# A change to a kernel

A Trainium2 kernel in Tile. Each change is traced through the code before it is run; then its result is given, and at the end why.

## The reference

~~~python
import jax, jax.numpy as jnp
from jax import lax
import numpy as np
D_MODEL = 1024
BATCH = 1
SEQ = 512
DEPTH = 2
EPS = 1e-6
CONV_WIDTH = 3
A_HEADS = 8
A_HEAD_DIM = 64
A_WIDTH = A_HEADS * A_HEAD_DIM
POOL_WINDOWS = (2, 4, 8, 16)
B_GROUPS = len(POOL_WINDOWS)
B_GROUP_DIM = 128
B_WIDTH = B_GROUPS * B_GROUP_DIM
EVEN_IN = 3 * A_WIDTH + B_WIDTH
EVEN_MIX = A_WIDTH + B_WIDTH
CHUNK = 128
C_HEADS = 8
C_HEAD_DIM = 128
C_WIDTH = C_HEADS * C_HEAD_DIM
D_FF = 2816
N_EVEN = (DEPTH + 1) // 2
N_ODD = DEPTH // 2
kernel_name = "hybrid_conv_pool_sgu_trunk"
def rms_norm(x, g):
    x32 = x.astype(jnp.float32)
    y = x32 * lax.rsqrt(jnp.mean(x32 * x32, axis=-1, keepdims=True) + EPS)
    return y.astype(x.dtype) * g
def causal_dwconv3(x, w):
    s = x.shape[1]
    xp = jnp.pad(x, ((0, 0), (CONV_WIDTH - 1, 0), (0, 0)))
    y = xp[:, 0:s] * w[0]
    for k in range(1, CONV_WIDTH):
        y = y + xp[:, k:k + s] * w[k]
    return y
def short_gated_conv(gate_b, gate_c, val, conv_w):
    return gate_b * causal_dwconv3(gate_c * val, conv_w)
def multiscale_pool(z, w_pool, pool_scale):
    b, s, _ = z.shape
    z32 = z.astype(jnp.float32).reshape(b, s, B_GROUPS, B_GROUP_DIM)
    cs = jnp.cumsum(z32, axis=1)
    pos = jnp.arange(1, s + 1, dtype=jnp.float32)[None, :, None]
    outs = []
    for g, w in enumerate(POOL_WINDOWS):
        csg = cs[:, :, g]
        shifted = jnp.pad(csg, ((0, 0), (w, 0), (0, 0)))[:, :s]
        count = jnp.minimum(pos, jnp.float32(w))
        outs.append((csg - shifted) / count - z32[:, :, g])
    pooled = jnp.stack(outs, axis=2).astype(z.dtype)
    mixed = jnp.einsum('bsgc,gcd->bsgd', pooled, w_pool)
    return mixed.reshape(b, s, B_WIDTH) * pool_scale
def chunked_spatial_gating(u, v, sgu_norm, w_spatial, b_spatial):
    b, s, _ = u.shape
    n = s // CHUNK
    vn = rms_norm(v, sgu_norm).reshape(b, n, CHUNK, C_HEADS, C_HEAD_DIM)
    mask = jnp.tril(jnp.ones((CHUNK, CHUNK), dtype=w_spatial.dtype))
    ws = w_spatial * mask
    gate = jnp.einsum('hts,bnshc->bnthc', ws, vn) + b_spatial.T[None, None, :, :, None]
    return u * gate.reshape(b, s, C_WIDTH)
def gated_conv_ffn(x, w_gate, w_up, conv_w, conv_b, w_down):
    g = jnp.einsum('bsd,df->bsf', x, w_gate)
    g = causal_dwconv3(g, conv_w) + conv_b
    up = jnp.einsum('bsd,df->bsf', x, w_up)
    return jnp.einsum('bsf,fd->bsd', jax.nn.silu(g) * up, w_down)
def setup_inputs(seed: int = 0) -> dict:
    key = jax.random.key(seed)
    ks = jax.random.split(key, 20)
    f32 = jnp.float32
    nrm = lambda k, shape, s: jax.random.normal(k, shape, f32) * s
    return {
        "x": nrm(ks[0], (BATCH, SEQ, D_MODEL), 1.0),
        "norm_mix": 1.0 + nrm(ks[1], (DEPTH, D_MODEL), 0.05),
        "norm_ffn": 1.0 + nrm(ks[2], (DEPTH, D_MODEL), 0.05),
        "final_norm": 1.0 + nrm(ks[3], (D_MODEL,), 0.05),
        "w_in_even": nrm(ks[4], (N_EVEN, D_MODEL, EVEN_IN), D_MODEL ** -0.5),
        "conv_a": nrm(ks[5], (N_EVEN, CONV_WIDTH, A_WIDTH), CONV_WIDTH ** -0.5),
        "w_pool": nrm(ks[6], (N_EVEN, B_GROUPS, B_GROUP_DIM, B_GROUP_DIM), B_GROUP_DIM ** -0.5),
        "pool_scale": 1.0 + nrm(ks[7], (N_EVEN, B_WIDTH), 0.1),
        "w_out_even": nrm(ks[8], (N_EVEN, EVEN_MIX, D_MODEL), EVEN_MIX ** -0.5),
        "w_in_odd": nrm(ks[9], (N_ODD, D_MODEL, 2 * C_WIDTH), D_MODEL ** -0.5),
        "sgu_norm": 1.0 + nrm(ks[10], (N_ODD, C_WIDTH), 0.05),
        "w_spatial": nrm(ks[11], (N_ODD, C_HEADS, CHUNK, CHUNK), CHUNK ** -0.5),
        "b_spatial": 1.0 + nrm(ks[12], (N_ODD, C_HEADS, CHUNK), 0.05),
        "w_out_odd": nrm(ks[13], (N_ODD, C_WIDTH, D_MODEL), C_WIDTH ** -0.5),
        "w_ffn_gate": nrm(ks[14], (DEPTH, D_MODEL, D_FF), D_MODEL ** -0.5),
        "w_ffn_up": nrm(ks[15], (DEPTH, D_MODEL, D_FF), D_MODEL ** -0.5),
        "conv_ffn": nrm(ks[16], (DEPTH, CONV_WIDTH, D_FF), CONV_WIDTH ** -0.5),
        "b_conv_ffn": nrm(ks[17], (DEPTH, D_FF), 0.02),
        "w_ffn_down": nrm(ks[18], (DEPTH, D_FF, D_MODEL), D_FF ** -0.5),
    }
def reference(x, norm_mix, norm_ffn, final_norm, w_in_even, conv_a, w_pool, pool_scale,
              w_out_even, w_in_odd, sgu_norm, w_spatial, b_spatial, w_out_odd,
              w_ffn_gate, w_ffn_up, conv_ffn, b_conv_ffn, w_ffn_down):
    h = x
    for layer in range(DEPTH):
        xn = rms_norm(h, norm_mix[layer])
        if layer % 2 == 0:
            i = layer // 2
            proj = jnp.einsum('bsd,de->bse', xn, w_in_even[i])
            a_b = proj[..., 0:A_WIDTH]
            a_c = proj[..., A_WIDTH:2 * A_WIDTH]
            a_v = proj[..., 2 * A_WIDTH:3 * A_WIDTH]
            z_b = proj[..., 3 * A_WIDTH:]
            y_a = short_gated_conv(a_b, a_c, a_v, conv_a[i])
            y_b = multiscale_pool(z_b, w_pool[i], pool_scale[i])
            mix = jnp.concatenate([y_a, y_b], axis=-1)
            h = h + jnp.einsum('bse,ed->bsd', mix, w_out_even[i])
        else:
            i = layer // 2
            proj = jax.nn.gelu(jnp.einsum('bsd,de->bse', xn, w_in_odd[i]), approximate=False)
            u = proj[..., :C_WIDTH]
            v = proj[..., C_WIDTH:]
            mix = chunked_spatial_gating(u, v, sgu_norm[i], w_spatial[i], b_spatial[i])
            h = h + jnp.einsum('bse,ed->bsd', mix, w_out_odd[i])
        hn = rms_norm(h, norm_ffn[layer])
        h = h + gated_conv_ffn(hn, w_ffn_gate[layer], w_ffn_up[layer], conv_ffn[layer],
                               b_conv_ffn[layer], w_ffn_down[layer])
    return rms_norm(h, final_norm)
_drawn_inputs = setup_inputs
def setup_inputs(seed=0):
    import zlib
    import numpy as np
    out = dict(_drawn_inputs(seed))
    spreads = {}
    factors = {'sgu_norm': 4.152, 'b_spatial': 2.868, 'b_conv_ffn': 5.152}
    for name, (base, spread) in spreads.items():
        noise = np.random.default_rng([zlib.crc32(name.encode()), seed]).standard_normal(out[name].shape)
        drawn = base * np.exp(spread * noise) if base else spread * noise
        out[name] = __import__('jax').numpy.asarray(drawn.astype(out[name].dtype))
    for name, factor in factors.items():
        out[name] = (out[name] * factor).astype(out[name].dtype)
    return out
~~~

## The kernel

This version passes the check below. Parts that the changes do not touch are left out, as marked.

~~~python
from contextlib import ExitStack
import concourse.bass as bass
import concourse.tile as tile
from concourse import mybir
from concourse._compat import with_exitstack
from concourse.masks import make_identity
F32 = mybir.dt.float32
F32R = mybir.dt.float32r
BF16 = mybir.dt.bfloat16
AF = mybir.ActivationFunctionType
ALU = mybir.AluOpType
PSUM = bass.MemoryType.PSUM
P = 128
D = 1024
S = 512
NK = D // P
# ... lines 17 to 21 left out
PAD = 16
WARM = 8
LINE = 64
@with_exitstack
def tile_trunk(ctx: ExitStack, tc: tile.TileContext, x, norm_mix, norm_ffn, final_norm,
# ... lines 27 to 32 left out
    cp = ctx.enter_context(tc.tile_pool(name="cp", bufs=1))
    wp = ctx.enter_context(tc.tile_pool(name="wp", bufs=1))
    tp = ctx.enter_context(tc.tile_pool(name="tp", bufs=2))
    ps_mm = ctx.enter_context(tc.tile_pool(name="ps_mm", bufs=7, space=PSUM))
    ps_aux = ctx.enter_context(tc.tile_pool(name="ps_aux", bufs=1, space=PSUM))
    def mm_bank(name):
        return ps_mm.tile([P, 512], F32, tag="mm", name=name)
    def aux_bank(name):
        return ps_aux.tile([P, 512], F32, tag="aux", name=name)
    idle = tp.tile([P, 512], BF16, tag="rstd", name="idle")
# ... lines 43 to 48 left out
    small = cp.tile([P, LINE], F32, name="small")
# ... lines 50 to 56 left out
    def params1():
        return params("1", [
            ("mix", rows_of(norm_mix[1]), NK), ("bsp", b_spatial[0], NK),
            ("ffn", rows_of(norm_ffn[1]), NK), ("cf", conv_rows(conv_ffn[1]), 3 * NF),
            ("bf", rows_of(b_conv_ffn[1]), NF)])
    inorder = tc.keep_in_program_order
    eps = small[:, 1:2]
    nc.gpsimd.memset(eps, EPS)
    inv_pos = small[:, PAD : 2 * PAD]
    for t in range(PAD):
        nc.gpsimd.memset(inv_pos[:, t : t + 1], 1.0 / (t + 1))
    def params(layer, rows_, queue=nc.sync):
        rows = sum(n for _, _, n in rows_)
        pk = cp.tile([P, P], F32, tag="pk", bufs=1, name=f"pk{layer}")
        at, views = 0, {}
        for key, ap, n in rows_:
            queue.dma_start(pk[at : at + n, :], ap)
            views[key] = at
            at += n
        ps = aux_bank(f"prm_ps{layer}")
# ... lines 77 to 84 stand in the diff
    def conv_rows(ap):
        return ap.rearrange("w (r p) -> (w r) p", p=P)
    def fetch(src, a, b, name):
        raw = wp.tile([P, a, b], F32, tag="raw", bufs=4, name=f"raw_{name}")
        nc.sync.dma_start(raw, src)
        return raw, a, b, name
    def weights(src, a, b, name):
        return parts(*fetch(src, a, b, name))
    def summed(raw, a, b, name):
        hi = wp.tile([P, a, b], F32R, tag="whi", bufs=6, name=f"whi_{name}")
        lo = wp.tile([P, a, b], F32R, tag="wlo", bufs=6, name=f"wlo_{name}")
        nc.scalar.activation(lo, raw, AF.Copy, scale=-1.0)
        nc.gpsimd.dma_start(lo, raw, accum_op=ALU.add)
        nc.scalar.activation(hi, raw, AF.Copy)
        return hi, lo
    def parts(raw, a, b, name):
        hi = wp.tile([P, a, b], F32R, tag="whi", bufs=6, name=f"whi_{name}")
        lo = wp.tile([P, a, b], F32R, tag="wlo", bufs=6, name=f"wlo_{name}")
        nc.scalar.activation(hi, raw, AF.Copy)
        nc.vector.tensor_tensor(lo, raw, hi.bitcast(F32), ALU.subtract)
        return hi, lo
    def mm3(ps, lhs, rhs, start, stop, order=lambda ins: ins):
        order(nc.tensor.matmul(ps, lhs[0], rhs[0], start=start, stop=False))
        nc.tensor.matmul(ps, lhs[0], rhs[1], start=False, stop=False)
        nc.tensor.matmul(ps, lhs[1], rhs[0], start=False, stop=stop)
    def group(name, outs, ks, lhs, rhs, tail, on_done, before=None, at_end=None,
              between=None):
        banks = {}
# ... lines 113 to 115 left out
        at = -1
        for i, j in order:
            if i > at and before is not None:
                before(ks[i])
            at = max(at, i)
# ... lines 121 to 141 left out
    hg = [cp.tile([P, 2, S], F32R, name=f"hg{k}") for k in range(NK)]
    hg = [(t[:, 0], t[:, 1], t) for t in hg]
    def hg_k(k):
        return hg[k][:2]
    class Norm:
        def __init__(self, name, gain, apart=False):
            self.name, self.gain, self.n, self.apart = name, gain, 0, apart
            self.ssq = tp.tile([P, S], F32, tag="ssq", bufs=1, name=f"ssq_{name}")
        def add(self, k):
            g = self.gain(k)
            nc.scalar.activation(hg[k][0], h[k], AF.Copy, scale=g)
            nc.vector.scalar_tensor_tensor(hg[k][1], h[k], g, hg[k][0].bitcast(F32),
                                           op0=ALU.mult, op1=ALU.subtract)
            self.square(k)
        def square(self, k, order=lambda ins: ins):
# ... lines 157 to 159 left out
                self.last = tp.tile([P, S], F32, tag="rstd", name=f"last_{self.name}")
                order(nc.scalar.activation(self.last, h[k], AF.Square))
            else:
                sq = tp.tile([P, S], F32, tag="sq", name=f"sq_{self.name}{k}")
# ... lines 164 to 178 left out
            r = tp.tile([P, S], F32, tag="rstd", name=f"rstd_{self.name}")
# ... lines 180 to 187 left out
    def work(key, n, name):
        if n == S:
            return tp.tile([P, S], F32, tag="sq", name=f"{key}_{name}")
        return tp.tile([P, LINE], F32, tag=key, bufs=1, name=f"{key}_{name}")[:, :n]
# ... lines 192 to 202 left out
    def inv_sqrt_cols(ss, n, name):
        r = tp.tile([P, LINE], F32, tag="rc", name=f"rc_{name}")[:, :n]
        inv_sqrt(r, ss, n, name)
        return r
    def split(pool, src, name, scale=1.0, tag="a", bufs=None):
        hi = pool.tile([P, S], F32R, tag=f"{tag}hi", bufs=bufs, name=f"{name}_hi")
        lo = pool.tile([P, S], F32R, tag=f"{tag}lo", bufs=bufs, name=f"{name}_lo")
        nc.scalar.activation(hi, src, AF.Copy, scale=scale)
        if isinstance(scale, float):
            nc.vector.tensor_tensor(lo, src, hi.bitcast(F32), ALU.subtract)
        else:
            nc.vector.scalar_tensor_tensor(lo, src, scale, hi.bitcast(F32),
# ... lines 215 to 221 stand in the diff
    ROW = S + PAD
    rows3 = cp.tile([P, NPADDED * ROW + PAD], F32, name="rows3")
    padded = [rows3[:, i * ROW : i * ROW + S + 2] for i in range(NPADDED)]
    for t in padded:
        nc.gpsimd.memset(t[:, 0:2], 0.0)
    turn = [0]
    def padded_tile():
        turn[0] += 1
        return padded[turn[0] % NPADDED]
    def project(name, w, acts, ks, norm, before=None):
        for gi in range(2):
            c0 = gi * 512
            chunks = {}
            for i in range(0, len(ks), 2):
                k0 = min(ks[i], ks[i + 1])
                hi, lo = weights(
                    w[k0 * P : (k0 + 2) * P, c0 : c0 + 512].rearrange("(k p) c -> p k c", p=P),
                    2, 512, f"{name}_{gi}_{k0}")
                chunks[k0], chunks[k0 + 1] = (hi, lo, 0), (hi, lo, 1)
            def lhs(k, j):
                hi, lo, n = chunks[k]
                cs = slice(j * P, (j + 1) * P)
                return hi[:, n, cs], lo[:, n, cs]
            def done(j, ps):
                k = gi * 4 + j
                nc.vector.tensor_tensor(h[k], ps, h[k], ALU.add)
                if norm is not None:
                    norm.add(k)
# ... lines 250 to 260 stand in the diff
                 between=None):
# ... lines 262 to 268 stand in the diff
        def wt_wide(k, j):
            return chunks[k]
        def tokens(k, j):
            cs = slice(j * P, (j + 1) * P)
            return hg[k][0][:, cs], hg[k][1][:, cs]
        if lhs_is_weight:
            group(name, range(4), list(range(NK)), wt, lambda k, j: hg_k(k), tail, on_done, before,
                  between=between)
        else:
            group(name, range(4), list(range(NK)), tokens, wt_wide, tail, on_done, before)
    def mixer0():
        nonlocal prm0
        w = w_in_even[0]
        with tc.tile_pool(name="m0", bufs=1) as mp:
            prm_mix = params("mix", [("mix", rows_of(norm_mix[0]), NK)], nc.scalar)
            norm = Norm("m0", lambda k: prm_mix("mix", k), apart=True)
# ... lines 285 to 294 left out
            raws = {}
            for k, n in ((0, 1), (1, 1), (2, 2), (4, 2)):
                load(k, n)
            def turn(k):
# ... lines 299 to 301 left out
                if k in raws:
                    raw, a, b, name = raws.pop(k)
# ... lines 304 to 308 left out
                g, src = prm_mix("mix", k), ps if k == 0 else h[k]
                def copy():
                    inorder(nc.vector.tensor_copy(h[k], ps))
# ... lines 312 to 320 left out
                def low():
                    inorder(nc.vector.scalar_tensor_tensor(
                        hg[k][1], src, g, hg[k][0].bitcast(F32), op0=ALU.mult, op1=ALU.subtract))
                for step in ((w_high, w_low, high, low, copy), (copy, high, low, w_high, w_low),
                             (w_high, copy, high, w_low, low))[min(k, 2)]:
                    step()
# ... lines 327 to 330 left out
            def ahead(k):
                if k == 0:
                    turn(0)
                elif k + 1 < NK:
                    turn(k + 1)
            W = S + PAD
            mix = {}
# ... lines 338 to 345 stand in the diff
                if g == 0:
                    norm.rstd_tokens()
                elif g == 2:
                    rstd[0] = norm.rstd_spread()
                    z_pool(0)
                    z_pool(1)
                z_copy(g, ps)
                if g > 1:
                    z_pool(g)
            def z_pool(g):
                win, z = WINDOWS[g], zs[g]
# ... lines 357 to 417 stand in the diff
        return {(key, half): fetch(
            (w_ffn_gate if key == "g" else w_ffn_up)[layer][half * 512 : (half + 1) * 512, cs]
            .rearrange("(k p) c -> p k c", p=P), 4, 256, f"{key}{layer}_{f}_{half}")
            for key, half in order}
    class Ffn:
        def __init__(self, layer, prm, norm, ap, sums, kept=()):
            self.layer, self.prm, self.ap, self.acts = layer, prm, ap, {}
            self.norm, self.sums = norm, sums
            self.t23, self.t41 = {}, {}
            self.rows, self.kept = {}, kept
            self.added, self.last_add = {}, None
        def conv(self, t, ft):
            ap, prm, n = self.ap, self.prm, f"{self.layer}_{ft}"
            c = tp.tile([P, S], F32, tag="sq", name=f"c{n}")
            nc.scalar.activation(c, t[:, 0:S], AF.Copy, scale=prm("cf", ft))
# ... lines 433 to 436 left out
        def silu(self, c, ft):
            f = ft - ft % 2
            if f not in self.rows:
                self.rows[f] = self.ap.tile([P, 2, S], F32, tag="s",
# ... lines 441 to 445 left out
        def act(self, ft, s):
            if ft == NF - 2 and self.kept:
                both = wp.tile([P, 2, S], F32R, tag="sum", bufs=3, name="a_last")
# ... lines 449 to 455 left out
        def pair_weights(self, f, order, by_dma=""):
            ch = {}
            for key, half in order:
                name = f"{key}{self.layer}_{f}_{half}"
                raw = wp.tile([P, 4, 2 * P], F32, tag="raw", bufs=4, name=f"raw_{name}")
# ... lines 461 to 467 left out
        def direct(self, f, normed, sets, ch, before=lambda i, j: None):
            layer = self.layer
            banks = {}
# ... lines 471 to 497 left out
        def normalize(self, kp):
            n, r = f"{self.layer}_{kp}", self.r
            x = wp.tile([P, 2, S], F32, tag="sum", bufs=3, name=f"x{n}")
# ... lines 501 to 503 left out
            def halves(dst, src):
                nc.scalar.activation(dst[0], src, AF.Copy)
                nc.vector.tensor_tensor(dst[1], src, dst[0].bitcast(F32), ALU.subtract)
            halves(hg[kp], x[:, 0, :])
            halves(hg[kp + NP], x[:, 1, :])
            b11, b12 = x[:, 0, :HALF], x[:, 0, HALF:]
            b21, b22 = x[:, 1, :HALF], x[:, 1, HALF:]
            t = wp.tile([P, 4, HALF], F32, tag="sum", bufs=3, name=f"t{n}")
# ... lines 512 to 518 left out
            for pair, src in ((self.t23[kp], t[:, :2, :]), (t41, t[:, 2:, :])):
# ... lines 520 to 523 left out
                nc.scalar.activation(lo, src, AF.Copy, scale=-1.0)
                nc.gpsimd.dma_start(lo, src, accum_op=ALU.add)
                nc.scalar.activation(hi, src, AF.Copy)
        def moving(self, product, kp):
            if product in (1, 2, 3):
                k = kp if product == 1 else kp + NP
                c = slice(HALF, S) if product == 3 else slice(0, HALF)
                return hg[k][2][:, :, c]
            if product in (6, 7):
                return self.t23[kp][:, :, product - 6, :]
            return self.t41[kp][:, :, {4: 0, 5: 1}[product], :]
        def wide(self, f, key):
            if self.layer:
                return {"g": "b", "u": "be"}[key]
            return {(18, "u"): "e", (20, "g"): "ae", (20, "u"): "be"}.get((f, key), "abe")
# ... lines 539 to 579 stand in the diff
                s12, s34 = (wp.tile([P, 2, 4, P], F32, tag="sum", bufs=3, name=f"{x}{key}_{n}")
                            for x in ("s12", "s34"))
                held = self.added.get(self.HOLD[key]) if layer == 0 else None
# ... lines 583 to 590 stand in the diff
                nc.vector.tensor_tensor(s34[:, 0], r0[:, :, :P], r0[:, :, P:], ALU.subtract)
                nc.vector.tensor_tensor(s34[:, 1], r1[:, :, :P], s12[:, 1], ALU.subtract)
                hi, lo = (parts if f == NF - 2 or (layer, f, key) == (1, 4, "u")
                          or layer == 0 and key == "u" else summed)(*raws[key, 1])
                for i, product in enumerate((2, 4)):
# ... lines 596 to 603 stand in the diff
            steps = {key: prepare(key) for key in "gu"}
            added = {}
            banks = {"g": {}, "u": {}}
            kept = ap.tile([P, 3, HALF], F32, tag="kept", bufs=1, name=f"kept{n}")
            pads = [padded_tile() for _ in range(2)]
            lo, hi = slice(2, 2 + HALF), slice(2 + HALF, 2 + S)
            dst = {("g", 1): pads[0][:, lo], ("g", 6): pads[0][:, hi], ("g", 7): pads[1][:, hi],
                   ("g", 4): pads[1][:, lo]}
            dst.update({("u", product): kept[:, i, :] for i, product in enumerate((1, 6, 7))})
            onto = {2: 1, 5: 7, 3: 6}
            s, pending = {}, {}
            def add(d, ps):
                for x in ps if isinstance(ps, tuple) else (ps,):
                    self.last_add = nc.vector.tensor_tensor(d, x, d, ALU.add)
            def whole(d, ps):
                if isinstance(ps, tuple):
# ... lines 620 to 623 left out
            def after(key, product, ps):
                if (key, product) in dst:
                    whole(dst[key, product], ps)
                elif product == 5 and (key, 7) not in pending:
                    pending[key, 5] = ps
                elif product in onto:
                    add(dst[key, onto[product]], ps)
                if (key, product) == ("u", 4):
                    if isinstance(ps, tuple):
                        d = tp.tile([P, S], F32, tag="sq", name=f"p4{n}")[:, :HALF]
                        whole(d, ps)
                        ps = d
                    pending["u", 4] = ps
                if product == 7:
                    add(dst[key, 7], pending[key, 5])
            for step in (self.ORDER if layer else self.ORDER0):
                if len(step) == 1:
                    next(steps[step])
                    continue
# ... lines 643 to 649 stand in the diff
                elif (key, product) == ("g", 3):
                    s[0] = self.silu(self.conv(pads[0], f), f)
            self.added = added
            nc.vector.tensor_tensor(s[1][:, HALF:], kept[:, 2, :], s[1][:, HALF:], ALU.mult)
            nc.vector.tensor_tensor(s[1][:, :HALF], pending["u", 4], s[1][:, :HALF], ALU.mult)
            self.act(f + 1, s[1])
            s0 = s[0].rearrange("p (a b) -> p a b", a=2)
            nc.vector.tensor_tensor(s0, kept[:, :2, :], s0, ALU.mult)
            self.act(f, s[0])
        def seven(self, f, steps=None):
            layer, ap, n = self.layer, self.ap, f"{self.layer}_{f}"
            raws = ffn_weights(layer, f, [(key, half) for key in "ug" for half in range(2)])
# ... lines 662 to 669 stand in the diff
            halves(w[0][:, 0], w[1][:, 0], r0[:, :, :P])
            put(1, w, 0)
            gate = [parts(*raws["g", 0])]
            s23 = wp.tile([P, 2, 4, P], F32, tag="sum", bufs=3, name=f"s23_{n}")
            s14 = wp.tile([P, 2, 4, P], F32, tag="sum", bufs=3, name=f"s14_{n}")
            nc.vector.tensor_tensor(s14[:, 0], r0[:, :, P:], r1[:, :, P:], ALU.add)
            nc.vector.tensor_tensor(s23[:, 0], s14[:, 0], r0[:, :, :P], ALU.subtract)
            nc.vector.tensor_tensor(s23[:, 1], r0[:, :, :P], r0[:, :, P:], ALU.subtract)
            w = pair("s23")
            halves(*w, s23)
            put(6, w, 0)
            put(7, w, 1)
            gate.append(parts(*raws["g", 1]))
            nc.vector.tensor_tensor(s14[:, 1], r1[:, :, :P], s23[:, 0], ALU.subtract)
            w = pair("s14")
            halves(*w, s14)
# ... lines 686 to 691 left out
            banks = {}
            def multiply(product):
                return self.multiply(banks, f"u{n}", product, stat[product])
# ... lines 695 to 703 left out
            kept = ap.tile([P, 3, HALF], F32, tag="kept", bufs=1, name=f"kept{n}")
            def keep(i, ps):
                nc.scalar.copy(kept[:, i, :], ps)
            def add(i, ps):
                nc.vector.tensor_tensor(kept[:, i, :], ps, kept[:, i, :], ALU.add)
            def step():
                if steps is not None:
                    next(steps)
# ... lines 712 to 730 left out
            p2 = multiply(2)
# ... lines 732 to 743 left out
        def hidden(self, f, before=lambda i, j: None, steps=None):
            if f == 0:
                def first(i, j):
                    before(i, j)
                    if (i, j) == (1, 0):
                        self.norm.rstd_tokens()
                    elif (i, j) == (2, 2):
                        self.r = self.norm.rstd_spread()
# ... lines 752 to 763 left out
    def ffn0(norm):
        nonlocal prm1
        with tc.tile_pool(name="f0", bufs=1) as ap:
# ... lines 767 to 778 left out
    def v_block(w, r, c, i):
        t = (wp.tile([P, 2, S], F32, tag="sum", bufs=3, name=f"v{r}{c}_{i}") if c else
             wp.tile([P, 2, S], F32, tag="raw", bufs=4, name=f"raw_v{r}{c}_{i}"))
        k = 4 * r + 2 * i
        cs = slice(D + c * S, D + (c + 1) * S)
# ... lines 784 to 789 left out
    def v_blocks(mp, w, v, v_gelu, loads, turn_spatial):
        def minus(dst, a, b):
            nc.vector.tensor_tensor(dst, a, b, ALU.subtract)
        mov = {}
        def give(product, i, raw, by_dma=False):
            mov[product, i] = (summed if by_dma else parts)(raw, 2, S, f"v{product}_{i}")
        b11, b12, b21, b22 = ([loads[r, c, i] for i in range(2)]
# ... lines 797 to 803 left out
        def sum_rows(kp):
            k, l = kp, kp + NP
            gk, gl = prm1("mix", k), prm1("mix", l)
            x, y = (tp.tile([P, 2, HALF], F32, tag="rstd", name=f"vx{n}_{kp}") for n in range(2))
            t = tp.tile([P, S], F32, tag="sq", name=f"vt{kp}")[:, :HALF]
            nc.vector.tensor_scalar_mul(t, h[l][:, b], gl)
            stt = nc.vector.scalar_tensor_tensor
# ... lines 811 to 826 left out
        banks = {}
        def multiply(product, at, on_done):
            for i in range(2):
                first = (at, i) not in banks
                if first:
                    banks[at, i] = mm_bank(f"v{at}{i}")
                ps = banks[at, i]
                for kp in range(NP):
                    hi, lo = stat(product, kp, i)
                    whi, wlo = (x[:, kp % 2, :] for x in mov[product, kp // 2])
                    for l, r, end in ((hi, whi, False), (hi, wlo, False),
                                      (lo, whi, kp == NP - 1)):
                        nc.tensor.matmul(ps, l, r, start=first, stop=end, skip_group_check=True)
                        first = False
                on_done(i, ps)
        def row(t, half):
            return v[t][:, half * S : (half + 1) * S]
        def add(dst, ps):
            nc.vector.tensor_tensor(dst, ps, dst, ALU.add)
# ... lines 846 to 866 left out
        for kp in range(NP):
# ... lines 868 to 885 left out
    def mixer1(norm):
        w = w_in_odd[0]
        with tc.tile_pool(name="m1", bufs=1) as mp:
# ... lines 889 to 898 left out
                wsT.append(wp.tile([P, NK, P], F32R, tag="sum", bufs=3, name="wsT_lo"))
# ... lines 900 to 919 left out
                sq = tp.tile([P, S], F32, tag="sq", name=f"sqv{half}_{t}")
# ... lines 921 to 925 left out
                    pair = pool.tile([P, 2, S], F32, tag="sum", bufs=n, name=f"u{half}_{t}")
# ... lines 927 to 954 left out
                    gt["pair"] = mp.tile([P, 2, S], F32, tag="v", bufs=4, name=f"gt{j}")
# ... lines 956 to 997 left out
    def ffn1(norm):
        with tc.tile_pool(name="f1", bufs=1) as ap:
# ... lines 1000 to 1035 left out
                def multiply(product, at, half, c):
                    (hi, lo), (whi, wlo) = stat[product], mov[product]
                    for i in range(2):
                        first = (at, i) not in banks
                        if first:
                            banks[at, i] = mm_bank(f"{name}{at}{i}")
                        ps = banks[at, i]
                        ts_ = slice(i * P, (i + 1) * P)
                        for k in range(2):
                            for l, r, end in ((hi, whi, False), (hi, wlo, False),
                                              (lo, whi, k == 1)):
                                nc.tensor.matmul(ps, l[:, k, ts_], r[:, k, :], start=first,
                                                 stop=end, skip_group_check=True)
                                first = False
                        dst = y[2 * half + i][:, c * 512 : (c + 1) * 512]
                        nc.vector.tensor_tensor(dst, ps, dst, ALU.add)
                def t_tile(i):
                    return wp.tile([P, 2, 512], F32, tag="sum", bufs=3, name=f"t{i}_{a}")
# ... lines 1054 to 1058 left out
                s1, s2 = (tp.tile([P, 2, HALF], F32, tag="rstd", name=f"as{i}_{a}")
                          for i in range(2))
# ... lines 1061 to 1103 left out
                sq = tp.tile([P, S], F32, tag="sq", name=f"sqf{t}_{c}")[:, :n]
# ... lines 1105 to 1141 left out
                    fin = wp.tile([P, D], F32, tag="raw", bufs=4, name="fin")
# ... lines 1143 to 1176 left out
def kernel(**inputs):
# ... lines 1178 to 1184 left out
    for name in _INS:
        a = _np.ascontiguousarray(inputs[name])
        arrays[f"in_{name}_dram"] = a
        args.append(nc.dram_tensor(f"in_{name}_dram", a.shape, _mybir.dt.from_np(a.dtype),
                                   kind="ExternalInput").ap())
    for i, (shape, dtype) in enumerate(_OUTS):
        dt = _mybir.dt.from_np(_np.dtype(dtype))
        args.append(nc.dram_tensor(f"out_{i}_dram", shape, dt, kind="ExternalOutput").ap())
# ... lines 1193 to 1196 left out
~~~

## The check

Each version is built for the chip and then run in the instruction-level simulator with its race detector on. The run must end, and the outputs must be finite and agree with the reference within bounds. A version can fail by a data race, a semaphore race, a deadlock, NaN or inf, wrong values, a read of memory that it has not written, or a refusal by the build. The simulator fills memory that was never written with NaN and refuses most reads of bytes that still belong to an earlier tile. Tile gives a tile its slot at its first write; tiles of one tag take their slots in the order in which the code first writes them, while other ready work may be reordered; a deadlock over slots is found when the kernel is built. The race detector takes semaphore waits and drains, with what follows from them, as order. Queue order serves between TensorE's matmuls and transposes, except in the row-tile case below; on another engine it does not order a compute instruction's write after an earlier compute instruction's read, whatever the distance. It also counts as data races, when nothing orders them, two engines on one PSUM bank and 32-partition quadrant, reads included; two matmuls from different row tiles of one tiling mode into one bank and quadrant; and two Pool instructions in which different Q7 cores both read or both write the same 16 partitions, the cores being counted from each operand's start partition. A wait on an engine's compute instruction covers its earlier compute instructions. Most reads of SBUF or PSUM bytes last written under another tensor's name are refused, padding included.

## Change 1, to the kernel above

~~~diff
--- before.py
+++ after.py
@@ -77,8 +77,8 @@
         nc.tensor.transpose(ps[:, :rows], pk[:rows, :], ident[:rows, :rows])
         sb = cp.tile([P, P], F32, tag="prm0" if layer == "0" else "prm1", name=f"prm{layer}")
         nc.vector.tensor_copy(sb[:, :rows], ps[:, :rows])
-        def col(key, i):
-            return sb[:, views[key] + i : views[key] + i + 1]
+        def col(key, i, n=1):
+            return sb[:, views[key] + i : views[key] + i + n]
         return col
     def rows_of(ap):
         return ap.rearrange("(r p) -> r p", p=P)
@@ -215,7 +215,7 @@
                                            op0=ALU.mult, op1=ALU.subtract)
         return hi, lo
     def conv3(dst, src, w0, w1, w2):
-        nc.vector.tensor_scalar_mul(dst, src[:, 0:S], w0)
+        nc.scalar.activation(dst, src[:, 0:S], AF.Copy, scale=w0)
         nc.vector.scalar_tensor_tensor(dst, src[:, 1 : S + 1], w1, dst, op0=ALU.mult, op1=ALU.add)
         nc.vector.scalar_tensor_tensor(dst, src[:, 2 : S + 2], w2, dst, op0=ALU.mult, op1=ALU.add)
     NPADDED = 3
@@ -250,11 +250,60 @@
             group(f"{name}{gi}", range(4), ks, lhs, lambda k, j: acts[k], 4, done,
                   before if gi == 0 else None)
     prm0 = prm1 = None
+    HALF = S // 2
+    NP = NK // 2
+    A, B = slice(0, HALF), slice(HALF, S)
+    BANK = {1: "a", 6: "a", 7: "a", 4: "a", 5: "e", 3: "e", 2: "b"}
+    LOW = (("av", 0), ("av", 2), ("av", 4), ("av", 6))
+    SUMMED = (("ab", 0, 2), ("ab", 0, 3), ("t", 0, 1), ("t", 1, 1), ("t", 2, 0), ("t", 2, 1), ("t", 3, 1))
+    ON_POOL = (0, 2, 3)
+    MIX = ("t0 t1 t2 t3 V0 b0 p0 p1 p3 b0 b0 p2 b1 b1 b1 b01 "
+           "b11 b05w b06 b16 b02w b07 b15w b12w b17 b04 b03w b14 b13w")
+    def halves(hi, lo, src):
+        nc.scalar.activation(hi, src, AF.Copy)
+        return nc.vector.tensor_tensor(lo, src, hi.bitcast(F32), ALU.subtract)
+    def split_low(hi, lo, src, by_dma):
+        if not by_dma:
+            return halves(hi, lo, src)
+        nc.scalar.activation(lo, src, AF.Copy, scale=-1.0)
+        nc.gpsimd.dma_start(lo, src, accum_op=ALU.add)
+        nc.scalar.activation(hi, src, AF.Copy)
+    def block_unit(name):
+        return [wp.tile([P, 2, 4, P], F32R, tag=f"w{x}", bufs=6, name=f"w{x}_{name}")
+                for x in ("hi", "lo")]
+    def block_product(banks, name, product, weights_, mov, wide):
+        at = BANK[product]
+        first = at not in banks
+        if first:
+            banks[at] = mm_bank(f"{name}{at}")
+        both, ps = banks[at], banks[at][:, :HALF]
+        hi, lo = weights_
+        if wide:
+            terms = [(both, hi[:, kp, :], b) for kp, b in enumerate(mov)]
+            terms += [(ps, lo[:, kp, :], b[:, 0]) for kp, b in enumerate(mov)]
+        else:
+            terms = [(ps, w[:, kp, :], b[:, i]) for kp, b in enumerate(mov)
+                     for w, i in ((hi, 0), (hi, 1), (lo, 0))]
+        for i, (o, l, r) in enumerate(terms):
+            nc.tensor.matmul(o, l, r, start=first, skip_group_check=True,
+                             stop=i == len(terms) - 1)
+            first = False
+        return (ps, both[:, HALF:]) if wide else ps
+    def add_to(d, ps):
+        for x in ps if isinstance(ps, tuple) else (ps,):
+            ins = nc.vector.tensor_tensor(d, x, d, ALU.add)
+        return ins
+    def copy_to(d, ps):
+        if isinstance(ps, tuple):
+            nc.scalar.copy(d, ps[0])
+            add_to(d, ps[1])
+        else:
+            nc.scalar.copy(d, ps)
     def in_fetch(name, w, c0, k, n):
         return fetch(w[k * P : (k + n) * P, c0 : c0 + 512].rearrange("(k p) c -> p k c", p=P),
                      n, 512, f"{name}_{k}")
-    def in_parts(chunks, k, raw):
-        hi, lo = parts(*raw)
+    def in_parts(chunks, k, raw, split=None):
+        hi, lo = (split or parts)(*raw)
         for i in range(raw[1]):
             chunks[k + i] = hi[:, i, :], lo[:, i, :]
     def in_group(name, w, c0, lhs_is_weight, on_done, tail, chunks=None, before=None,
@@ -262,7 +311,7 @@
         if chunks is None:
             chunks = {}
             for k in range(0, NK, 2):
-                in_parts(chunks, k, in_fetch(name, w, c0, k, 2))
+                in_parts(chunks, k, in_fetch(name, w, c0, k, 2), summed if (name, k) in LOW else None)
         def wt(k, j):
             cs = slice(j * P, (j + 1) * P)
             return chunks[k][0][:, cs], chunks[k][1][:, cs]
@@ -338,8 +387,10 @@
             pooled = {}
             rstd = [None]
             zs = {}
+            flat = mp.tile([P, 8 * S], F32, tag="area", bufs=1, name="flat")
+            turns = [0]
             def z_copy(g, ps):
-                zs[g] = mp.tile([P, S + LINE], F32, tag="z", bufs=2, name=f"z{g}")[:, :W]
+                zs[g] = flat[:, g % 2 * W : (g % 2 + 1) * W]
                 nc.gpsimd.memset(zs[g][:, :PAD], 0.0)
                 nc.scalar.copy(zs[g][:, PAD:], ps)
             def z_done(g, ps):
@@ -357,61 +408,185 @@
                 nc.vector.tensor_tensor(z[:, PAD:], z[:, PAD:], rstd[0], ALU.mult)
                 s, step = z, 1
                 while step < win:
-                    s2 = mp.tile([P, S + LINE], F32, tag="zs", bufs=3, name=f"zs{g}_{step}")[:, :W]
+                    at = (2 + turns[0] % 3) * W
+                    turns[0] += 1
+                    s2 = flat[:, at : at + W]
                     lo_c = 2 * step - 1
                     nc.vector.tensor_tensor(s2[:, lo_c:], s[:, lo_c:], s[:, lo_c - step : W - step],
                                             ALU.add)
                     s, step = s2, 2 * step
-                pl = mp.tile([P, S], F32, tag="pl", bufs=2, name=f"pl{g}")
+                pl = flat[:, 5 * W + g % 2 * S : 5 * W + (g % 2 + 1) * S]
                 nc.vector.scalar_tensor_tensor(pl, s[:, PAD:], 1.0 / win, z[:, PAD:],
                                                op0=ALU.mult, op1=ALU.subtract)
                 e = win - 1
                 nc.vector.tensor_tensor(pl[:, :e], s[:, PAD : PAD + e], inv_pos[:, :e], ALU.mult)
                 nc.vector.tensor_tensor(pl[:, :e], pl[:, :e], z[:, PAD : PAD + e], ALU.subtract)
-                pooled[g] = split(mp, pl, f"pl{g}", tag="mix", bufs=8)
+                t = mp.tile([P, 2, S], F32R, tag="mix", bufs=4, name=f"pl{g}")
+                halves(t[:, 0], t[:, 1], pl)
+                pooled[g] = t[:, 0], t[:, 1]
             in_group("z", w, 1536, True, z_done, 2, zchunks, ahead, lambda: turn(1))
             prm0 = params0()
-            wpl = mp.tile([P, 4, P], F32, name="wpl")
+            wpl = mp.tile([P, 8, P], F32, tag="w4", bufs=2, name="wpl")[:, :4]
             nc.sync.dma_start(wpl, w_pool[0].rearrange("g c d -> c g d"))
-            wpl_hi = mp.tile([P, 4, P], F32R, name="wpl_hi")
-            wpl_lo = mp.tile([P, 4, P], F32R, name="wpl_lo")
+            wpl_both = mp.tile([P, 8, P], F32R, tag="w4", bufs=2, name="wpl_both")
+            wpl_hi, wpl_lo = wpl_both[:, :4], wpl_both[:, 4:]
             ac = {}
             def c_done(j, ps):
+                if j == 0:
+                    ac["r"] = tp.tile([P, S], F32, tag="sq", name="r2")
+                    nc.scalar.activation(ac["r"], rstd[0], AF.Square)
                 if j % 2 == 0:
                     ac["pair"] = mp.tile([P, 2, S], F32, tag="four", bufs=2, name=f"ac{j}")
-                t = ac["pair"][:, j % 2, :]
-                nc.vector.tensor_tensor(t, ps, rstd[0], ALU.mult)
-                nc.gpsimd.tensor_tensor(t, t, rstd[0], ALU.mult)
-                ac[j] = t
+                ac[j] = ac["pair"][:, j % 2, :]
+                nc.vector.tensor_tensor(ac[j], ps, ac["r"], ALU.mult)
             in_group("ac", w, 512, True, c_done, 4)
             inorder(nc.scalar.activation(wpl_hi, wpl, AF.Copy))
             inorder(nc.vector.tensor_tensor(wpl_lo, wpl, wpl_hi.bitcast(F32), ALU.subtract))
-            cv = {}
-            def v_done(j, ps):
+            forms, slots = {}, []
+            minus = small[:, 4 : 4 + NK]
+            nc.vector.tensor_scalar_mul(minus, prm_mix("mix", 0, NK), -1.0)
+            def make_forms(kp):
+                k, l = kp, kp + NP
+                gk, gl = prm_mix("mix", k), prm_mix("mix", l)
+                x = wp.tile([P, 4, HALF], F32, tag="sum", bufs=3, name=f"fx{kp}")
+                t = tp.tile([P, S], F32, tag="sq", name=f"ft{kp}")[:, :HALF]
+                nc.scalar.activation(t, h[l][:, B], AF.Copy, scale=gl)
+                stt = nc.vector.scalar_tensor_tensor
+                stt(x[:, 1], h[k][:, B], minus[:, k : k + 1], t, op0=ALU.mult, op1=ALU.add)
+                stt(x[:, 0], h[k][:, A], gk, x[:, 1], op0=ALU.mult, op1=ALU.add)
+                stt(x[:, 2], h[l][:, A], gl, x[:, 0], op0=ALU.mult, op1=ALU.subtract)
+                nc.vector.tensor_tensor(x[:, 3], t, x[:, 0], ALU.subtract)
+                if kp == 0:
+                    slots.append(mp.tile([P, 4, 2, 2, HALF], F32R, tag="area", bufs=1, name="area"))
+                forms[kp] = [mp.tile([P, 2, 2, HALF], F32R, tag="T", bufs=4, name=f"T{kp}"),
+                             slots[0][:, kp]]
+                for n, t in enumerate(forms[kp]):
+                    split_low(t[:, 0], t[:, 1], x[:, 2 * n : 2 * n + 2], ("t", kp, n) in SUMMED)
+            def moving(product, kp):
+                if product in (6, 7):
+                    return forms[kp][0][:, :, product - 6]
+                if product in (4, 5):
+                    return forms[kp][1][:, :, product - 4]
+                return hg[kp if product == 1 else kp + NP][2][:, :, B if product == 3 else A]
+            kept = {}
+            class Stage:
+                def __init__(self, name, w, rows, c0, moving, finish):
+                    self.name, self.w, self.rows, self.c0 = name, w, rows, c0
+                    self.moving, self.finish = moving, finish
+                    self.stat, self.waits, self.raws = {}, {}, {}
+                    self.banks, self.seen, self.steps = {}, {}, {}
+                def first(self, c):
+                    if c % 2 == 0:
+                        for d in (c, c + 1):
+                            at = self.c0 + d * 256
+                            for half in range(2):
+                                self.raws[d, half] = fetch(
+                                    self.w[self.rows[half] : self.rows[half] + 512, at : at + 256]
+                                    .rearrange("(k p) c -> p k c", p=P), 4, 256,
+                                    f"{self.name}{d}_{half}")
+                        self.a11 = block_unit(f"a11_{self.name}{c}")
+                    self.banks[c], self.seen[c] = {}, set()
+                    kept[c] = None
+                def prepare(self, c):
+                    name, stat = self.name, self.stat
+                    self.first(c)
+                    r0, r1 = self.raws[c, 0][0], self.raws[c, 1][0]
+                    hi, lo = self.a11[0][:, c % 2], self.a11[1][:, c % 2]
+                    halves(hi, lo, r0[:, :, :P])
+                    stat[c, 1] = hi, lo
+                    s12, s34 = (wp.tile([P, 2, 4, P], F32, tag="sum", bufs=3, name=f"{x}{name}{c}")
+                                for x in ("s12", "s34"))
+                    tt = nc.vector.tensor_tensor
+                    tt(s12[:, 0], r0[:, :, P:], r1[:, :, P:], ALU.add)
+                    tt(s12[:, 1], s12[:, 0], r0[:, :, :P], ALU.subtract)
+                    hi, lo = block_unit(f"s12{name}{c}")
+                    split_low(hi, lo, s12, (name, c, 1) in SUMMED)
+                    stat[c, 5], stat[c, 6] = (hi[:, 0], lo[:, 0]), (hi[:, 1], lo[:, 1])
+                    yield
+                    tt(s34[:, 0], r0[:, :, :P], r0[:, :, P:], ALU.subtract)
+                    tt(s34[:, 1], r1[:, :, :P], s12[:, 1], ALU.subtract)
+                    hi, lo = (summed if (name, c, 2) in SUMMED else parts)(*self.raws[c, 1])
+                    stat[c, 2], stat[c, 4] = (hi[:, :, :P], lo[:, :, :P]), (hi[:, :, P:], lo[:, :, P:])
+                    yield
+                    hi, lo = block_unit(f"s34{name}{c}")
+                    split_low(hi, lo, s34, (name, c, 3) in SUMMED)
+                    stat[c, 7], stat[c, 3] = (hi[:, 0], lo[:, 0]), (hi[:, 1], lo[:, 1])
+                    yield
+                def step(self, c):
+                    if c not in self.steps:
+                        self.steps[c] = self.prepare(c)
+                    next(self.steps[c])
+                def multiply(self, c, p, wide):
+                    ps = block_product(self.banks[c], f"{self.name}{c}", p, self.stat[c, p],
+                                       [self.moving(p, kp) for kp in range(NP)], wide)
+                    self.after(c, p, ps)
+                def after(self, c, p, ps):
+                    seen, waits = self.seen[c], self.waits
+                    if kept[c] is None:
+                        kept[c] = mp.tile([P, 4, HALF], F32, tag="w4", bufs=2,
+                                          name=f"kept_{self.name}{c}")
+                    k = kept[c]
+                    d = {1: 0, 2: 0, 6: 1, 3: 1, 7: 2, 5: 2}.get(p)
+                    if p in (1, 6, 7):
+                        copy_to(k[:, d], ps)
+                    elif p == 4 and isinstance(ps, tuple):
+                        waits[c, 4] = tp.tile([P, S], F32, tag="sq", name=f"p4{self.name}{c}")[:, :HALF]
+                        copy_to(waits[c, 4], ps)
+                    elif p == 4 or p == 5 and 7 not in seen:
+                        waits[c, p] = ps
+                    else:
+                        add_to(k[:, d], ps)
+                    seen.add(p)
+                    if p == 7 and 5 in seen:
+                        add_to(k[:, 2], waits[c, 5])
+                    if p in (4, 5, 7) and {4, 5, 7} <= seen:
+                        self.finish(2 * c + 1, ((B, k[:, 2]), (A, waits[c, 4])))
+                    if p in (1, 2, 3, 6) and {1, 2, 3, 6} <= seen:
+                        self.finish(2 * c, ((None, k[:, :2]),))
+            def times(dst, t, pieces):
+                for cs, src in pieces:
+                    d, m = (x.rearrange("p (a b) -> p a b", a=2) if cs is None else x[:, cs]
+                            for x in (dst, t))
+                    nc.vector.tensor_tensor(d, src, m, ALU.mult)
+            def v_done(j, pieces):
                 p = padded_tile()
-                nc.vector.tensor_tensor(p[:, 2:], ps, ac[j], ALU.mult)
-                if j % 2 == 0:
-                    cv["pair"] = wp.tile([P, 2, S], F32, tag="sum", bufs=3, name=f"cv{j}")
-                t = cv["pair"][:, j % 2, :]
-                conv3(t, p, *(prm0("ca", 4 * i + j) for i in range(3)))
-                nc.gpsimd.tensor_tensor(t, t, rstd[0], ALU.mult)
-                cv[j] = t
-            in_group("av", w, 1024, True, v_done, 4)
-            for g in range(4):
+                times(p[:, 2:], ac[j], pieces)
+                conv3(ac[j], p, *(prm0("ca", 4 * i + j) for i in range(3)))
+                (nc.gpsimd if j in ON_POOL else nc.vector).tensor_tensor(
+                    ac[j], ac[j], rstd[0], ALU.mult)
+            def b_done(j, pieces):
+                times(ac[j], ac[j], pieces)
+                t = mp.tile([P, 2, S], F32R, tag="T", bufs=4, name=f"ya{j}")
+                halves(t[:, 0], t[:, 1], ac[j])
+                mix[j] = t[:, 0], t[:, 1]
+            def pool_product(g):
                 ps = mm_bank(f"pm{g}")
                 mm3(ps, (wpl_hi[:, g, :], wpl_lo[:, g, :]), pooled[g], True, True)
-                mix[4 + g] = split(mp, ps, f"yb{g}", scale=prm0("psc", g), tag="mix", bufs=8)
-            def b_done(j, ps):
-                nc.vector.tensor_tensor(cv[j], ps, cv[j], ALU.mult)
-                mix[j] = split(mp, cv[j], f"ya{j}", tag="mix", bufs=8)
-            in_group("ab", w, 0, True, b_done, 4)
+                t = mp.tile([P, 2, S], F32R, tag="mix", bufs=4, name=f"yb{g}")
+                psc = prm0("psc", g)
+                nc.scalar.activation(t[:, 0], ps, AF.Copy, scale=psc)
+                nc.vector.scalar_tensor_tensor(t[:, 1], ps, psc, t[:, 0].bitcast(F32),
+                                               op0=ALU.mult, op1=ALU.subtract)
+                mix[4 + g] = t[:, 0], t[:, 1]
+            stages = {"b": Stage("ab", w, (0, 512), 0, moving, b_done)}
+            for step in MIX.split():
+                what, c = step[0], int(step[1])
+                if what == "t":
+                    make_forms(c)
+                elif what == "V":
+                    in_group("av", w, 1024, True,
+                             lambda j, ps: v_done(j, ((slice(0, S), ps),)), 4)
+                elif what == "p":
+                    pool_product(c)
+                elif len(step) == 2:
+                    stages[what].step(c)
+                else:
+                    stages[what].multiply(c, int(step[2]), step[3:] == "w")
             nxt = Norm("f0", lambda k: prm0("ffn", k), apart=True)
             project("oe", w_out_even[0], mix, [4, 5, 6, 7, 0, 1, 2, 3], nxt)
             return nxt
     PARTS = (((0, 2), 0, 2), ((4,), 2, 6), ((6, 8), 6, 10), ((10, 12), 10, 14),
              ((14, 16), 14, 18), ((18, 20), 18, 22))
-    HALF = S // 2
-    NP = NK // 2
     PAIRS = [k for i in range(NP) for k in (i, i + NP)]
     def ffn_weights(layer, f, order):
         cs = slice(f * P, (f + 2) * P)
@@ -539,41 +714,18 @@
         HOLD = dict(g=('u', 1), u=('g', 2))
         ORDER = "g g g u u u g1 u1 g5 g6 u5 u6 g2 g7 u2 u7 g4 g3 u4 u3".split()
         ORDER0 = "g g g1 u1 u u u5 g6 g g5 u u6 u2 g7 u7 g2 g4 g3 u3 u4".split()
-        BANK = {1: "a", 6: "a", 7: "a", 4: "a", 5: "e", 3: "e", 2: "b"}
         def multiply(self, banks, name, product, weights_, wide=False):
-            at = self.BANK[product]
-            first = at not in banks
-            if first:
-                banks[at] = mm_bank(f"{name}{at}")
-            both, ps = banks[at], banks[at][:, :HALF]
-            hi, lo = weights_
-            mov = [self.moving(product, kp) for kp in range(NP)]
-            if wide:
-                terms = [(both, hi[:, kp, :], b) for kp, b in enumerate(mov)]
-                terms += [(ps, lo[:, kp, :], b[:, 0]) for kp, b in enumerate(mov)]
-            else:
-                terms = [(ps, w[:, kp, :], b[:, i]) for kp, b in enumerate(mov)
-                         for w, i in ((hi, 0), (hi, 1), (lo, 0))]
-            for i, (o, l, r) in enumerate(terms):
-                nc.tensor.matmul(o, l, r, start=first, skip_group_check=True,
-                                 stop=i == len(terms) - 1)
-                first = False
-            return (ps, both[:, HALF:]) if wide else ps
-        def unit(self, name):
-            return [wp.tile([P, 2, 4, P], F32R, tag=f"w{x}", bufs=6, name=f"w{x}_{name}")
-                    for x in ("hi", "lo")]
-        def halves(self, hi, lo, src):
-            nc.scalar.activation(hi, src, AF.Copy)
-            return nc.vector.tensor_tensor(lo, src, hi.bitcast(F32), ALU.subtract)
+            return block_product(banks, name, product, weights_,
+                                 [self.moving(product, kp) for kp in range(NP)], wide)
         def both(self, f):
             layer, ap, n = self.layer, self.ap, f"{self.layer}_{f}"
             raws = ffn_weights(layer, f, [(key, half) for half in range(2) for key in "gu"])
             stat = {}
             def put(key, product, hi_lo, i):
                 stat[key, product] = hi_lo[0][:, i], hi_lo[1][:, i]
-            w = self.unit(f"a11_{n}")
+            w = block_unit(f"a11_{n}")
             for i, key in enumerate("gu"):
-                self.halves(w[0][:, i], w[1][:, i], raws[key, 0][0][:, :, :P])
+                halves(w[0][:, i], w[1][:, i], raws[key, 0][0][:, :, :P])
                 put(key, 1, w, i)
             def prepare(key):
                 r0, r1 = raws[key, 0][0], raws[key, 1][0]
@@ -583,8 +735,8 @@
                 with tc.issue_after(held.ins) if held is not None else ExitStack():
                     nc.vector.tensor_tensor(s12[:, 0], r0[:, :, P:], r1[:, :, P:], ALU.add)
                 nc.vector.tensor_tensor(s12[:, 1], s12[:, 0], r0[:, :, :P], ALU.subtract)
-                w = self.unit(f"s12{key}_{n}")
-                self.halves(*w, s12)
+                w = block_unit(f"s12{key}_{n}")
+                halves(*w, s12)
                 put(key, 5, w, 0)
                 put(key, 6, w, 1)
                 yield
@@ -596,8 +748,8 @@
                     c = slice(i * P, (i + 1) * P)
                     stat[key, product] = hi[:, :, c], lo[:, :, c]
                 yield
-                w = self.unit(f"s34{key}_{n}")
-                self.last_low = self.halves(*w, s34)
+                w = block_unit(f"s34{key}_{n}")
+                self.last_low = halves(*w, s34)
                 put(key, 7, w, 0)
                 put(key, 3, w, 1)
                 yield
@@ -643,7 +795,7 @@
                 key, product = step[0], int(step[1])
                 after(key, product, self.multiply(banks[key], f"{key}{n}", product,
                                                   stat[key, product],
-                                                  self.BANK[product] in self.wide(f, key)))
+                                                  BANK[product] in self.wide(f, key)))
                 added[key, product] = self.last_add
                 if (key, product) == ("g", 4):
                     s[1] = self.silu(self.conv(pads[1], f + 1), f + 1)
@@ -662,8 +814,7 @@
             r0, r1 = raws["u", 0][0], raws["u", 1][0]
             stat = {}
             def pair(name):
-                return self.unit(f"{name}_{n}")
-            halves = self.halves
+                return block_unit(f"{name}_{n}")
             def put(product, hi_lo, i):
                 stat[product] = hi_lo[0][:, i], hi_lo[1][:, i]
             w = pair("a11")
~~~

### Trace

1. The diff, hunk by hunk.
 - `col(key, i, n=1)`: a parameter view may span n columns.
 - `conv3`: the first tap moves from VectorE to a ScalarE Copy with column scale `w0`.
 - Hoisted helpers: `halves`, `split_low`, `block_unit` (tags whi/wlo), `block_product` (mm banks), `add_to`, `copy_to`, `HALF`, `NP`, `BANK`. `in_parts` gains `split`; the "av" weights go through `summed`.
 - z path: tiles z, zs and pl become slices of `flat`, tag "area".
 - mixer0: `wpl` and `wpl_both` on "w4"; mix on 4 slots; `r2` on "sq"; `minus` in `small[:, 4:12]`; forms on "T" and "area"; `Stage` replaces the "ab" group by seven products per 256 features.
 - `Ffn` methods become the shared functions.

2. `col`: existing callers pass two arguments, so n=1 gives the old slice. `prm_mix("mix", 0, NK)` gives [P,8] and `minus` is [P,8]. Tag prm1 has one slot, shared by "mix" and the later layer "1". `prm1` is assigned in `ffn0`, after mixer0, so the longer life of the mix tile does not cross it.

3. `conv3`: does its destination `ac[j]` still feed `p`? `times(p[:,2:], ac[j], pieces)` reads it on VectorE before ScalarE overwrites it. This is a cross-engine WAR, and Tile emits that wait. Both later taps read `p` and `dst`. Columns 0:2 of `p` were zeroed. Math: c_done gives c·r², `p` is c·v·r², conv follows, then the multiply by `rstd[0]` supplies b's factor. The reference is matched.

4. `flat`: W=528. z uses columns 0:1056, the step buffers 1056:2640, pl 2640:3664 of 4096. Are all read bytes written? Step 1: lo_c=1 writes 1:528 and reads z 0:527, where the memset covers 0:16 and the copy covers the rest. Step 2: lo_c=3 reads from column 1 of the former buffer, its first written column. Step 8: lo_c=15 reads from 7, the first column the step-4 buffer wrote. The final read starts at 16. Every step reads one buffer and writes the next of three, so no overlap. z2 overwrites z0 only after `z_pool(0)` and `z_pool(1)` in the g==2 branch. All of this has one tensor name, so the stale-name refusal cannot arise.

5. "area": `flat` is 4096 words; `area` is 4·2·2·256 = 4096 words. `area` first writes come in `make_forms(0)`, after every z_pool in code order, and nothing of z depends on forms. One slot closes.

6. "mix": pl0..pl3 fill four slots. MIX runs p0 p1 p3 p2. Does yb3, third written, wait on pl2? Slots come from a free pool, and pl3 is free after its own matmuls. Even in a rotating scheme, p2's matmuls need only another mm bank and not yb3. No cycle.

7. "w4": wpl, wpl_both, kept_ab0, kept_ab1, each 4 KiB. kept_ab0 is first written after b01, by which time wpl was consumed by `wpl_lo`. kept_ab1 comes after b11, beyond p2, the last reader of wpl_both. `wpl_both` halves are both written before `mm3`.

8. "T": T0..T3 are read by products 6 and 7 only; the last is b17. The first ya tile is written at b04, where {4,5,7} is complete for c=0. b04 follows b17, so ya takes freed slots.

9. Weight slots: units before b01 are a11, s12_0, parts_0, s34_0, s12_1, parts_1, s34_1. That is seven against bufs=6. Is this a slot deadlock? The seventh needs a slot released; a11's goes free after the b01 and b11 matmuls. Those need only a11 and hg, with banks a0 and a1. None of them reads s34_1; its first reader is b17. Independent ready work can go ahead, so the wait ends. On "sum", s34_1 is the fourth tile and takes the slot of s12_0, whose readers are s34_0 and its split. On "raw", four fetches fill four slots once the av raws are read.

10. Forms by value, with B11=gk·h[k][A], B12=gk·h[k][B], B21=gl·h[l][A], B22=t. x1=B22−B12, x0=B11+x1, x2=B21−x0, x3=B22−x0=B12−B11. `moving`: 6 gives x0, 7 gives x1, 4 gives x2, 5 gives x3. Stationaries: S1=r0[P:]+r1[P:], S2=S1−r0[:P], S3=r0[:P]−r0[P:], S4=r1[:P]−S2. These are Winograd's seven products with P4's sign folded into x2.

11. Banks for c=0, order 1,5w,6,2w,7,4,3w. Bank a holds P1, then P1+P6, +P7, +P4; only product 1 has start. kept0=P1+P2; kept1=P1+P6 plus e=P5+P3; kept2=P1+P6+P7+P5; waits4=P1+P6+P7+P4. These are C11, C12, C22, C21. Does b03w disturb P5 before it is read? At 7, `add_to(k[:, 2], waits[c, 5])` is recorded before b03w, so the matmul is ordered after that read. Wide sums: the low half is hi·hi plus lo·hi, the high half hi·lo; `add_to` adds both. For c=1, 15w precedes 17 likewise. The two stages use six banks of seven.

12. Finishing: `finish(2c, k[:, :2])` gives [P,2,256] against ac rearranged the same. `finish(2c+1)` places kept2 in B and waits4 in A. VectorE has at most one PSUM input in each. No Pool instruction touches PSUM; the Pool multiply uses SBUF `ac` and `rstd` from partition 0, each core on its own 16 partitions.

13. `split_low` by DMA: lo=−src rounded, then accumulate src, then hi. The Trainium skill's DMA page ties accumulate and cast to GpSimd's queue, and `nc.gpsimd.dma_start` is used. It also warns that accumulates beside other accesses of the same bytes lose writes; each lo half is a separate region, and Tile waits on the first write and before the matmul.

14. `minus` lies in columns 4:12 of `small`. eps is column 1, inv_pos 16:32. Lines 50 to 56 are left out, so another user of 4:12 cannot be excluded, nor is one printed.

15. Space. Removed from m0: z 4608, zs 6912, pl 4096, mixhi/mixlo 32768, wpl trio 6144, in all 54528. Added: area 16384, mix 16384, w4 8192, T 16384, in all 57344. Growth is 2816 bytes. Printed tiles outside m0: hg 32768, h presumably 16384, rows3 6400, parameters and small near 2300, wp 77824, tp near 11000, about 147000. With m0 at 57344 plus "four" 8192 the total is near 212500, against about 208 KiB. Left-out lines hold further tiles, so this total is not exact; it is very tight and stays a real risk.

16. `Ffn`: printed uses of `self.unit`, `self.halves` and `self.BANK` are all replaced. `normalize` keeps its own two-argument `halves` locally, and `seven` resolves to the outer three-argument one.

17. Weighing: dataflow, slots and arithmetic close. The riskiest new access is ya over T, closed by b04 following b17 in MIX. The remaining doubt is SBUF space, a build refusal, ahead of an unseen user of `small[:, 4:12]`. The sharing of tags shows no printed overflow. Forecast: it passes.

Verdict before the run: it passes the check (chance of passing: 75 in 100).

### Result

The version passed the check. It also gave the right result on a Trainium2 chip.

## Why change 1 passed

A near version gave wrong values:

~~~text
output 0 (1, 512, 1024): relative error 6.878e-01 (under 2e-2 is asked for); farthest at (0, 223, 568): -1.7508093118667603 for 3.39735746383667
~~~

From that version to this one:

~~~diff
--- before.py
+++ after.py
@@ -259,5 +259,5 @@
     ON_POOL = (0, 2, 3)
     MIX = ("t0 t1 t2 t3 V0 b0 p0 p1 p3 b0 b0 p2 b1 b1 b1 b01 "
-           "b11 b05w b06 b16 b02 b07w b15w b12w b17w b04w b03w b14w b13w")
+           "b11 b05w b06 b16 b02w b07 b15w b12w b17 b04 b03w b14 b13w")
     def halves(hi, lo, src):
         nc.scalar.activation(hi, src, AF.Copy)
@@ -455,5 +455,5 @@
                 stt(x[:, 1], h[k][:, B], minus[:, k : k + 1], t, op0=ALU.mult, op1=ALU.add)
                 stt(x[:, 0], h[k][:, A], gk, x[:, 1], op0=ALU.mult, op1=ALU.add)
-                stt(x[:, 2], h[l][:, A], minus[:, l : l + 1], x[:, 0], op0=ALU.mult, op1=ALU.add)
+                stt(x[:, 2], h[l][:, A], gl, x[:, 0], op0=ALU.mult, op1=ALU.subtract)
                 nc.vector.tensor_tensor(x[:, 3], t, x[:, 0], ALU.subtract)
                 if kp == 0:
~~~

The near version breaks the seven-product scheme at the sign of the fourth product. Bank a starts only with product 1; products 6, 7 and 4 then add to the same columns, and with no other start in this bank the matmuls without start can only add to the columns already written. The block for odd features and tokens 0:256 needs P1+P6+P7 minus `r1[:, :, P:]` times (x0 − B21), so the moving form must carry the minus. `stt(x[:, 2], h[l][:, A], gl, x[:, 0], op0=ALU.mult, op1=ALU.subtract)` gives B21 − x0, and the sum in `waits[c, 4]` is right.

The near version used `minus[:, l : l + 1]` with `op1=ALU.add`, which gives x0 − B21, while `after` and `BANK` stayed the same. P4 was then added with the wrong sign. The message fits: relative error 6.878e-01, farthest at token 223, inside the half that this block feeds.

The differing widths in `MIX` do not explain it: with `b07w` and `b04w` the upper half of bank a holds the hi·lo terms of both, and `add_to` includes them. The separate effect of each hunk was not run. The rule follows from the code's algebra.

The trace in hindsight. The forecast was right. Step 10 decided it: x2 = B21 − x0 with "P4's sign folded into x2", used in step 11, where waits4 = P1+P6+P7+P4 is recounted as correct. Recounted: 54528 bytes removed, 57344 added, growth 2816. Steps 14 and 15 rested on left-out lines; the result settles that the build found space and that no other user of `small[:, 4:12]` spoils the values. Step 17 called the ya tiles over T the riskiest access; that ordering does hold, though the near version failed on the sign closed in step 10.

To carry over. When products of a Strassen-like scheme accumulate in one PSUM bank, expand each output block by hand and check that every required minus sits in an operand, since the matmul there only adds.
